# Query projection of the differential attention computed channel-major, with the query RMS factor moved into the softmax scale

A Trainium2 kernel in Tile, reviewed for correctness before it was run.

## The reference

~~~python
import math
import jax, jax.numpy as jnp
from jax import lax
import numpy as np
D_MODEL = 1024
BATCH = 1
SEQ = 1024
DEPTH = 1
DA_HEADS = 4
DA_QK_DIM = 64
DA_V_DIM = 2 * DA_QK_DIM
DA_QK_WIDTH = DA_HEADS * 2 * DA_QK_DIM
DA_WIDTH = DA_HEADS * DA_V_DIM
DN_HEADS = 4
DN_K_DIM = 128
DN_V_DIM = 128
DN_WIDTH = DN_HEADS * DN_V_DIM
DN_QKV_WIDTH = DN_HEADS * (2 * DN_K_DIM + DN_V_DIM)
CONV_WIDTH = 4
CHUNK = 64
MIX_WIDTH = DA_WIDTH + DN_WIDTH
D_FF = 4 * D_MODEL
Q_BLOCK = 128
EPS = 1e-6
IN_WIDTH = 2 * DA_QK_WIDTH + DA_WIDTH + DN_QKV_WIDTH + DN_WIDTH + 2 * DN_HEADS
SPLIT_1 = DA_QK_WIDTH
SPLIT_2 = SPLIT_1 + DA_QK_WIDTH
SPLIT_3 = SPLIT_2 + DA_WIDTH
SPLIT_4 = SPLIT_3 + DN_QKV_WIDTH
SPLIT_5 = SPLIT_4 + DN_WIDTH
SPLIT_6 = SPLIT_5 + DN_HEADS
kernel_name = "hymba_diffattn_gdn_sqrelu"
def rms_norm(x, w):
    xf = x.astype(jnp.float32)
    y = xf * lax.rsqrt(jnp.mean(xf * xf, axis=-1, keepdims=True) + EPS)
    return (y * w.astype(jnp.float32)).astype(x.dtype)
def l2_norm(x):
    xf = x.astype(jnp.float32)
    return xf * lax.rsqrt(jnp.sum(xf * xf, axis=-1, keepdims=True) + EPS)
def diff_attention(q, k, v, lam):
    B, S = q.shape[0], q.shape[1]
    nb = S // Q_BLOCK
    scale = DA_QK_DIM ** -0.5
    k_pos = jnp.arange(S)
    q_blocks = jnp.moveaxis(q.reshape(B, nb, Q_BLOCK, DA_HEADS, 2, DA_QK_DIM), 1, 0)
    starts = jnp.arange(nb) * Q_BLOCK
    def block(args):
        qb, start = args
        s = jnp.einsum('bqhcd,bkhcd->bhcqk', qb, k,
                       preferred_element_type=jnp.float32) * scale
        causal = (start + jnp.arange(Q_BLOCK))[:, None] >= k_pos[None, :]
        s = jnp.where(causal, s, jnp.finfo(jnp.float32).min)
        p = jax.nn.softmax(s, axis=-1)
        a = p[:, :, 0] - lam * p[:, :, 1]
        return jnp.einsum('bhqk,bkhe->bqhe', a.astype(v.dtype), v)
    out = lax.map(block, (q_blocks, starts))
    return jnp.moveaxis(out, 0, 1).reshape(B, S, DA_HEADS, DA_V_DIM)
def causal_conv_silu(x, w):
    C = x.shape[-1]
    y = lax.conv_general_dilated(
        x, w[:, None, :].astype(x.dtype), window_strides=(1,),
        padding=[(CONV_WIDTH - 1, 0)], dimension_numbers=('NWC', 'WIO', 'NWC'),
        feature_group_count=C)
    return jax.nn.silu(y)
def gated_delta_rule(q, k, v, g, beta):
    B, S, H, Dk = k.shape
    Dv = v.shape[-1]
    n = S // CHUNK
    def chunks(t):
        t = jnp.moveaxis(t.astype(jnp.float32), 2, 1)
        return t.reshape((B, H, n, CHUNK) + t.shape[3:])
    q, k, v, g, beta = (chunks(q * Dk ** -0.5), chunks(k), chunks(v), chunks(g), chunks(beta))
    g = jnp.cumsum(g, axis=-1)
    tri = jnp.tril(jnp.ones((CHUNK, CHUNK), dtype=bool))
    strict = jnp.tril(jnp.ones((CHUNK, CHUNK), dtype=bool), -1)
    gdiff = g[..., :, None] - g[..., None, :]
    decay = jnp.where(tri, jnp.exp(jnp.where(tri, gdiff, 0.0)), 0.0)
    k_beta = k * beta[..., None]
    v_beta = v * beta[..., None]
    Lmat = jnp.where(strict, jnp.einsum('bhncd,bhnjd->bhncj', k_beta, k) * decay, 0.0)
    rhs = jnp.concatenate([v_beta, k_beta * jnp.exp(g)[..., None]], axis=-1)
    sol = lax.linalg.triangular_solve(Lmat, rhs, left_side=True, lower=True, unit_diagonal=True)
    u, w = sol[..., :Dv], sol[..., Dv:]
    qk = jnp.where(tri, jnp.einsum('bhncd,bhnjd->bhncj', q, k) * decay, 0.0)
    xs = tuple(jnp.moveaxis(t, 2, 0) for t in (q, k, u, w, qk, g))
    def step(state, inp):
        q_c, k_c, u_c, w_c, qk_c, g_c = inp
        v_new = u_c - jnp.einsum('bhcd,bhde->bhce', w_c, state)
        o = (jnp.einsum('bhcd,bhde->bhce', q_c * jnp.exp(g_c)[..., None], state)
             + jnp.einsum('bhcj,bhje->bhce', qk_c, v_new))
        g_last = g_c[..., -1]
        k_dec = k_c * jnp.exp(g_last[..., None] - g_c)[..., None]
        state = state * jnp.exp(g_last)[..., None, None] + jnp.einsum('bhcd,bhce->bhde', k_dec, v_new)
        return state, o
    state0 = jnp.zeros((B, H, Dk, Dv), jnp.float32)
    _, o = lax.scan(step, state0, xs)
    o = jnp.moveaxis(o, 0, 2).reshape(B, H, S, Dv)
    return jnp.moveaxis(o, 1, 2)
def setup_inputs(seed: int = 0) -> dict:
    key = jax.random.key(seed)
    ks = jax.random.split(key, 20)
    f32 = jnp.float32
    nrm = lambda k, shape, s: jax.random.normal(k, shape, f32) * s
    dt = jnp.exp(jax.random.uniform(ks[12], (DEPTH, DN_HEADS), f32, math.log(1e-3), math.log(1e-1)))
    return {
        "x": jax.random.normal(ks[0], (BATCH, SEQ, D_MODEL), f32),
        "norm1_w": 1.0 + nrm(ks[1], (DEPTH, D_MODEL), 0.02),
        "w_in": nrm(ks[2], (DEPTH, D_MODEL, IN_WIDTH), D_MODEL ** -0.5),
        "lambda_q1": nrm(ks[3], (DEPTH, DA_QK_DIM), 0.1),
        "lambda_k1": nrm(ks[4], (DEPTH, DA_QK_DIM), 0.1),
        "lambda_q2": nrm(ks[5], (DEPTH, DA_QK_DIM), 0.1),
        "lambda_k2": nrm(ks[6], (DEPTH, DA_QK_DIM), 0.1),
        "q_norm_w": 1.0 + nrm(ks[7], (DEPTH, DA_QK_DIM), 0.02),
        "k_norm_w": 1.0 + nrm(ks[8], (DEPTH, DA_QK_DIM), 0.02),
        "da_out_norm_w": 1.0 + nrm(ks[9], (DEPTH, DA_V_DIM), 0.02),
        "conv_w": nrm(ks[10], (DEPTH, CONV_WIDTH, DN_QKV_WIDTH), CONV_WIDTH ** -0.5),
        "A_log": jnp.log(jax.random.uniform(ks[11], (DEPTH, DN_HEADS), f32, 1.0, 16.0)),
        "dt_bias": dt + jnp.log(-jnp.expm1(-dt)),
        "dn_out_norm_w": 1.0 + nrm(ks[13], (DEPTH, DN_V_DIM), 0.02),
        "w_out": nrm(ks[14], (DEPTH, MIX_WIDTH, D_MODEL), MIX_WIDTH ** -0.5),
        "norm2_w": 1.0 + nrm(ks[15], (DEPTH, D_MODEL), 0.02),
        "w_up": nrm(ks[16], (DEPTH, D_MODEL, D_FF), D_MODEL ** -0.5),
        "w_down": nrm(ks[17], (DEPTH, D_FF, D_MODEL), D_FF ** -0.5),
    }
def reference(x, norm1_w, w_in, lambda_q1, lambda_k1, lambda_q2, lambda_k2, q_norm_w, k_norm_w,
              da_out_norm_w, conv_w, A_log, dt_bias, dn_out_norm_w, w_out, norm2_w, w_up, w_down):
    B, S = x.shape[0], x.shape[1]
    for l in range(DEPTH):
        h = rms_norm(x, norm1_w[l])
        proj = h @ w_in[l]
        da_q, da_k, da_v, dn_qkv, dn_z, dn_a, dn_b = jnp.split(
            proj, [SPLIT_1, SPLIT_2, SPLIT_3, SPLIT_4, SPLIT_5, SPLIT_6], axis=-1)
        da_q = rms_norm(da_q.reshape(B, S, DA_HEADS, 2, DA_QK_DIM), q_norm_w[l])
        da_k = rms_norm(da_k.reshape(B, S, DA_HEADS, 2, DA_QK_DIM), k_norm_w[l])
        da_v = da_v.reshape(B, S, DA_HEADS, DA_V_DIM)
        lam_init = 0.8 - 0.6 * math.exp(-0.3 * l)
        lam = (jnp.exp(jnp.sum(lambda_q1[l].astype(jnp.float32) * lambda_k1[l].astype(jnp.float32)))
               - jnp.exp(jnp.sum(lambda_q2[l].astype(jnp.float32) * lambda_k2[l].astype(jnp.float32)))
               + lam_init)
        da_o = diff_attention(da_q, da_k, da_v, lam)
        da_o = rms_norm(da_o, da_out_norm_w[l]) * (1.0 - lam_init)
        dn_qkv = causal_conv_silu(dn_qkv, conv_w[l])
        dn_q, dn_k, dn_v = jnp.split(dn_qkv, [DN_HEADS * DN_K_DIM, 2 * DN_HEADS * DN_K_DIM], axis=-1)
        dn_q = l2_norm(dn_q.reshape(B, S, DN_HEADS, DN_K_DIM))
        dn_k = l2_norm(dn_k.reshape(B, S, DN_HEADS, DN_K_DIM))
        dn_v = dn_v.reshape(B, S, DN_HEADS, DN_V_DIM)
        beta = jax.nn.sigmoid(dn_b.astype(jnp.float32))
        g = -jnp.exp(A_log[l].astype(jnp.float32)) * jax.nn.softplus(
            dn_a.astype(jnp.float32) + dt_bias[l].astype(jnp.float32))
        dn_o = gated_delta_rule(dn_q, dn_k, dn_v, g, beta).astype(x.dtype)
        dn_o = rms_norm(dn_o, dn_out_norm_w[l]) * jax.nn.silu(dn_z.reshape(B, S, DN_HEADS, DN_V_DIM))
        mix = jnp.concatenate([da_o.reshape(B, S, DA_WIDTH), dn_o.reshape(B, S, DN_WIDTH)], axis=-1)
        x = x + mix @ w_out[l]
        h = rms_norm(x, norm2_w[l])
        x = x + jnp.square(jax.nn.relu(h @ w_up[l])) @ w_down[l]
    return x
_drawn_inputs = setup_inputs
def setup_inputs(seed=0):
    import zlib
    import numpy as np
    out = dict(_drawn_inputs(seed))
    spreads = {}
    factors = {'lambda_q1': 4.156,
     'lambda_k1': 3.019,
     'lambda_q2': 8.0,
     'q_norm_w': 5.334,
     'k_norm_w': 5.876,
     'da_out_norm_w': 5.063,
     'dn_out_norm_w': 7.342,
     'norm2_w': 3.504}
    for name, (base, spread) in spreads.items():
        noise = np.random.default_rng([zlib.crc32(name.encode()), seed]).standard_normal(out[name].shape)
        drawn = base * np.exp(spread * noise) if base else spread * noise
        out[name] = __import__('jax').numpy.asarray(drawn.astype(out[name].dtype))
    for name, factor in factors.items():
        out[name] = (out[name] * factor).astype(out[name].dtype)
    return out
~~~

## The kernel before

This version passed the check below.

Parts that the change does not touch are left out, as marked.

~~~python
import math
from contextlib import ExitStack
import concourse.bass as bass
import concourse.tile as tile
from concourse import mybir
from concourse.masks import make_identity
from concourse._compat import with_exitstack
F32 = mybir.dt.float32
F32R = mybir.dt.float32r
BF16 = mybir.dt.bfloat16
AF = mybir.ActivationFunctionType
ALU = mybir.AluOpType
AX = mybir.AxisListType
PSUM = bass.MemoryType.PSUM
DRAM = bass.MemoryType.DRAM
P = 128
SEQ = 1024
DM = 1024
KB = DM // P
NT = SEQ // P
HEADS = 4
DQK = 64
FF = 4096
EPS = 1e-6
LAM_INIT = 0.8 - 0.6 * math.exp(0.0)
UC = 260
MARGIN = 0.25
SCAN_START = 18000.0
MIX_T = 5000.0
TURN_T = 1500.0
HEAD_T = 4500.0
DMA_T = 2500.0
AHEAD = 2
class Interleave:
    HOP = 180.0
    def __init__(self):
        self.now, self.held, self.queue, self.streams, self.count = 0.0, {}, {}, [], 0
    def add(self, prio, gen, delay=0.0, res=None):
        self.streams.append([prio, self.count, gen, self.now + delay, res])
        self.count += 1
        self.streams.sort(key=lambda x: x[:2])
    def pe(self, ns):
        self.now += ns
    def slot(self, eng, t, ns):
# ... lines 45 to 71 left out
    def run(self):
        while self.streams:
# ... lines 74 to 81 left out
            except StopIteration:
                self.streams.remove(x)
def act(n, accum=False):
    return "S", 55.0 + 0.83 * n + (93.0 if accum else 0.0)
def vec(n, extra=0.0):
    return "V", 68.0 + 1.045 * n + extra
def powr(n):
# ... lines 89 to 96 left out
):
    nc = tc.nc
    V, S, G, T = nc.vector, nc.scalar, nc.gpsimd, nc.tensor
# ... lines 100 to 103 left out
    const = ctx.enter_context(tc.tile_pool(name="const", bufs=1))
    dram = ctx.enter_context(tc.tile_pool(name="dram", bufs=1, space=DRAM))
    hpool = ctx.enter_context(tc.tile_pool(name="hpool", bufs=1))
    wctx = ctx.enter_context(ExitStack())
    wpool = wctx.enter_context(tc.tile_pool(name="wpool", bufs=1, side="right"))
    whpool = wctx.enter_context(tc.tile_pool(name="whpool", bufs=1, side="right"))
    FORMS = {"wraw": (wpool, [P, 2 * UC], F32, 2), "wL0": (wpool, [P, KB * UC], F32R, 1),
             "wL1": (wpool, [P, KB * UC], F32R, 1), "wH0": (whpool, [P, KB * UC], F32R, 1),
             "wH1": (whpool, [P, KB * UC], F32R, 1), "nss": (whpool, [P, 2], F32, 2), "nr": (whpool, [P, 1], F32, 2),
             "nrt": (whpool, [P, 1], F32, 4)}
    ahead, turns = {}, {"wH": 0, "wL": 0}
    def laid(tag):
# ... lines 116 to 118 left out
        return pool.tile(shape, dt, tag=tag, name=tag, bufs=bufs)
# ... lines 120 to 123 left out
    for tag in ("wraw", "wL0", 0, 1, 2, "wL1", "padL", "wH0", "nss", "nr", "nrt", 3, "wH1", "padH"):
        if tag in FORMS:
            ahead[tag] = laid(tag)
        elif tag in range(4):
            smalls.append((wpool, whpool)[tag // 3].tile([P, 32], F32, name=f"small{tag}"))
        else:
            (wpool if tag == "padL" else whpool).tile([P, 8 if tag == "padL" else 80], F32, name=tag)
    zg_d = dram.tile([NT, P, 512], F32, name="zg_d")
    park_d = dram.tile([HEADS, NT, P, 5, P], F32, name="park_d")
    mixn_d = dram.tile([NT, P, 512], F32, name="mixn_d")
    mixa_d = dram.tile([NT, P, 256], F32, name="mixa_d")
    fsx_d = dram.tile([P, 1024], F32, name="fsx_d")
    fsg_d = dram.tile([P, 1024], F32, name="fsg_d")
    qk_d = dram.tile([2, 2, NT, P, 2, 2 * P], F32, name="qk_d")
    v_d = dram.tile([2, NT, P, 2, P], F32, name="v_d")
    acc_d = dram.tile([NT, P, DM], F32, name="acc_d")
    ud = {i: dram.tile([FF // 512, P, 2, 512], F32, name=f"ud{i}") for i in range(1, 8)}
    hH = hpool.tile([P, KB, SEQ], F32R, name="hH")
    hL = hpool.tile([P, KB, SEQ], F32R, name="hL")
    def load_unit(src, k0=0, nk=KB):
        width = src.shape[-1]
        wh, wl = staged("wH"), staged("wL")
        wh = wh[:, :nk * width].rearrange("p (k c) -> p k c", k=nk)
        wl = wl[:, :nk * width].rearrange("p (k c) -> p k c", k=nk)
        st = 2 * UC // width
        for k in range(0, nk, st):
            raw = laid("wraw")[:, :st * width].rearrange("p (k c) -> p k c", k=st)
            nc.sync.dma_start(raw, src[:, k0 + k:k0 + k + st, :])
            S.copy(wh[:, k:k + st, :], raw)
            V.tensor_tensor(wl[:, k:k + st, :], raw, wh[:, k:k + st, :].bitcast(F32), ALU.subtract)
        return wh, wl
    class Quarters:
        def __init__(self):
            self.loads, self.raws, self.rounds, self.steps = [], [], [], {}
        def plan(self, src, k0=0, nk=KB):
            st = nk // 4
            self.loads += [src[:, k0 + k:k0 + k + st, :] for k in range(0, nk, st)]
        def load(self, later=False):
            if not self.loads:
                return
            src = self.loads.pop(0)
            t = laid("wraw")[:, :512].rearrange("p (k c) -> p k c", k=src.shape[1])
            with tc.issue_after(newest["SP"].ins) if later and "SP" in newest else ExitStack():
                nc.sync.dma_start(t, src)
            self.raws.append(t)
# ... lines 169 to 175 left out
        def begin(self, dsts, n=0):
# ... lines 177 to 184 left out
            self.n = n
        def block(self):
            f = self.steps.pop(self.n, None)
            self.n += 1
# ... lines 189 to 218 left out
    ident = const.tile([P, P], F32, name="ident")
    make_identity(nc, ident)
    neghalf = const.tile([P, 32], F32, name="neghalf")
    V.memset(neghalf, -0.5)
    poshalf = const.tile([P, 4], F32, name="poshalf")
    V.memset(poshalf, 0.5)
    def rstd(o, ss, scale, eps, pool, tag, n):
        t = pool.tile([P, n], F32, tag=tag, name=tag) if pool else laid(tag)
# ... lines 227 to 243 left out
    pj = pctx.enter_context(tc.tile_pool(name="pj", bufs=2, space=PSUM))
    p1ctx = ctx.enter_context(ExitStack())
    ph = p1ctx.enter_context(tc.tile_pool(name="ph", bufs=2, space=PSUM, side="right"))
    pm = p1ctx.enter_context(tc.tile_pool(name="pm", bufs=2, space=PSUM, side="right"))
    pt_ = p1ctx.enter_context(tc.tile_pool(name="pt_", bufs=2, space=PSUM, side="right"))
    spctx = ExitStack()
    sp = spctx.enter_context(tc.tile_pool(name="sp", bufs=1, reuse_waits="tile"))
    gpctx = ExitStack()
    gp = gpctx.enter_context(tc.tile_pool(name="gp", bufs=1))
    n1ctx = ExitStack()
    n1 = n1ctx.enter_context(tc.tile_pool(name="n1", bufs=1, side="right"))
    ab = const.tile([P, NT, 8], F32, name="ab")
    def z_unit():
        ops = [staged(t).rearrange("p (k c) -> p k c", k=KB) for t in ("wH", "wL")]
        raws = []
        for k in range(0, KB, 2):
            raw = n1.tile([P, 2 * UC], F32, tag="wraw", name="wraw", bufs=8)
# ... lines 261 to 263 left out
    w1c = n1.tile([P, KB], F32, name="w1c")
    nc.scalar.dma_start(w1c, w1_cols)
    cuts = (slice(0, 4), slice(4, 8))
    def load_xT(tb, parts=1):
        xTs[tb] = n1.tile([P, KB, P], F32, tag="xT", name="xT", bufs=6)
# ... lines 269 to 271 left out
    def load_x(tb):
        xts[tb] = n1.tile([P, DM], F32, tag="xt", name="xt", bufs=5)
# ... lines 274 to 286 left out
    dnw4 = n1.tile([P, 4, P], F32, name="dnw4")
# ... lines 288 to 296 left out
    def z_mm(tb, u, pool=pj, tag="pj", mid=None, at=2):
        ps = pool.tile([P, 512], F32, tag=tag, name="ps_z")
# ... lines 299 to 307 left out
    def z_raw(tb, u, pool, tag, mid=None, at=2):
        ps = pool.tile([P, 512], F32, tag=tag, name="ps_z")
# ... lines 310 to 314 left out
    def z_gate(tb, u, ps, raw=False):
        n = UC if u == 0 else 252
        th = n1.tile([P, UC], F32, tag="zth", name="zth", bufs=2)
        zg = n1.tile([P, UC], F32, tag="zg", name="zg", bufs=7)
        y = ps
        if raw:
            y = n1.tile([P, UC], F32, tag="zy", name="zy", bufs=1)
# ... lines 322 to 339 left out
    def z_square(tb):
        ss = n1.tile([P, 1], F32, tag="nss", name="nss", bufs=4)
        S.activation(xts[tb], xts[tb], AF.Square, accum_out=ss)
        sums[tb] = ss
    def z_root(tb):
        r = roots[tb] = n1.tile([P, 1], F32, name=f"nr{tb}")
        rstd(r, sums[tb], 1.0 / DM, EPS, n1, "nrt", 1)
    def z_diag(tb):
        diags[tb] = n1.tile([P, P], F32, tag="dg", name="dg", bufs=4)
        S.activation(diags[tb], ident, AF.Copy, scale=roots[tb])
    def z_spread(tb):
        ps = pm.tile([P, 512], F32, tag="pm", name="ps_r")
# ... lines 352 to 369 left out
    ones = gp.tile([P, P], F32, name="ones")
    V.memset(ones, 1.0)
    tri = sp.tile([P, P], F32, name="tri")
    gt_f = gp.tile([P, P], F32, name="gt_f")
    blk = gp.tile([P, P], F32, name="blk")
    caus_f = gp.tile([P, P], F32, name="caus_f")
# ... lines 376 to 386 left out
    with tc.manual_schedule(engines={T.engine, V.engine, S.engine, G.engine}):
        pw = pm.tile([P, 512], F32, tag="pm", name="ps_w")
# ... lines 389 to 462 left out
    identb = const.tile([P, P], BF16, name="identb")
    V.tensor_copy(identb, ident)
    gt_r = gp.tile([P, P], F32R, name="gt_r")
    V.tensor_copy(gt_r, gt_f)
    caus = const.tile([P, P], BF16, name="caus")
    V.tensor_copy(caus, caus_f)
    rows = gp.tile([50, P], F32, name="rows")
# ... lines 470 to 473 left out
    pv = const.tile([P, 50], F32, name="pv")
    ps = ph.tile([P, 512], F32, tag="ph", name="ps_pv")
    T.transpose(ps[:, :50], rows, ident[:50, :50])
    V.tensor_copy(pv, ps[:, :50])
    qw = const.tile([P, 1], F32, name="qw")
    V.tensor_scalar(qw, pv[:, 48:49], DQK ** -0.5, None, ALU.mult)
    kw = pv[:, 49:50]
    lamt = gp.tile([P, 4, DQK], F32, name="lamt")
    for i, lv in enumerate((lambda_q1, lambda_k1, lambda_q2, lambda_k2)):
        nc.sync.dma_start(lamt[:, i, :], lv.partition_broadcast(P))
    lamp = gp.tile([P, 2, DQK], F32, name="lamp")
    lamv = lamt.rearrange("p (a b) d -> p a b d", b=2)
    V.tensor_tensor(lamp, lamv[:, :, 0, :], lamv[:, :, 1, :], ALU.mult)
    lams = gp.tile([P, 2], F32, name="lams")
    V.tensor_reduce(lams, lamp, axis=AX.X, op=ALU.add)
    S.activation(lams, lams, AF.Exp)
    nlam = const.tile([P, 1], F32, name="nlam")
    V.tensor_tensor(nlam, lams[:, 1:2], lams[:, 0:1], ALU.subtract)
    V.tensor_scalar(nlam, nlam, -LAM_INIT, None, ALU.add)
    dawb = const.tile([P, P], F32, name="dawb")
# ... lines 494 to 498 left out
    c32 = lambda name: sp.tile([P, 32], F32, name=name)
    beta, gg, neg_eg, eg, elast, ediff = (c32(n) for n in ("beta", "gg", "neg_eg", "eg", "elast", "ediff"))
    alog = gp.tile([P, 4], F32, name="alog")
    nc.sync.dma_start(alog, A_log.partition_broadcast(P))
    dtb = gp.tile([P, 4], F32, name="dtb")
# ... lines 504 to 509 left out
    ea = gp.tile([P, 4], F32, name="ea")
    S.activation(ea, alog, AF.Exp)
    behind.close()
    n32 = lambda name: gp.tile([P, 32], F32, name=name)
# ... lines 514 to 530 left out
    gghr = sp.tile([P, 32], F32R, name="gghr")
    gglr = sp.tile([P, 32], F32R, name="gglr")
# ... lines 533 to 535 left out
    ps = ph.tile([P, 512], F32, tag="ph", name="ps_g")
    T.matmul(ps[:, 0:32], tri, gg, start=True, stop=True)
    T.matmul(ps[:, 32:64], ones, gg, start=True, stop=True)
    cg = gp.tile([P, 64], F32, name="cg")
# ... lines 540 to 547 left out
    sf = s1ctx.enter_context(tc.tile_pool(name="sf", bufs=1, reuse_waits="tile", side="right"))
    sa = s1ctx.enter_context(tc.tile_pool(name="sa", bufs=1, reuse_waits="tile", side="right"))
    fx = sf.tile([P, 1024], F32, name="fx")
    fg = sf.tile([P, 1024], F32, name="fg")
    ft = sf.tile([P, 256], F32, name="ft")
    G.memset(fg, 0.0)
    G.memset(fg[:, ::33], 1.0)
    def ta(name, bufs, dt=F32):
        return sa.tile([P, 512], dt, tag=name, name=name, bufs=bufs)
    ssq, ssk, rq, bp, kds, vsc = smalls + [sp.tile([P, 32], F32, name=n) for n in ("kds", "vsc")]
    rvs = ssk
    cps = [sa.tile([P, 1028], F32, name=f"cp{i}") for i in range(2)]
    for cp in cps:
        V.memset(cp[:, 0:3], 0.0)
    def dn_proj(kind):
        for pr in range(2):
            with tc.issue_after(x_last.ins) if kind == 1 and pr == 0 else ExitStack():
                w = load_unit(w_units[6 + 2 * kind + pr])
            for hl in range(2):
# ... lines 567 to 569 left out
                for hf in range(2):
                    ps = pj.tile([P, 512], F32, tag="pj", name="ps_dn")
# ... lines 572 to 594 left out
    def park(h, hf, slot, src):
        nc.sync.dma_start(park_d[h, 4 * hf:4 * hf + 4, :, slot, :].rearrange("c p d -> p c d"), v4(src))
    def put_blocks(dst, src):
        for a in range(4):
            s = slice(32 * a, 32 * a + 32)
            nc.sync.dma_start(dst[:, s].rearrange("(b s) r -> s b r", s=32),
                              src[s].rearrange("s (b r) -> s b r", r=32))
    def get_blocks(dst, src):
        k = dst.shape[1] // P
        src = src.rearrange("(a s) (k b r) -> b s k a r", s=32, k=k, r=32)
# ... lines 605 to 612 left out
    def transposed(src):
        ps = pt_.tile([P, 512], F32, tag="pt", name="ps_t")
# ... lines 615 to 617 left out
    def gram(l, r):
        ps = pm.tile([P, 512], F32, tag="pm", name="ps_m")
# ... lines 620 to 624 left out
    for h in range(HEADS):
        for hf in range(2):
# ... lines 627 to 631 left out
            pse = ph.tile([P, 512], F32, tag="ph", name="ps_e")
# ... lines 633 to 636 left out
            dtm = sa.tile([P, 512], F32, name=f"dtm{h}{hf}")
# ... lines 638 to 653 left out
    for h, hf, y, th in skew(dn_proj(1)):
# ... lines 655 to 663 left out
        sk = sp.tile([P, 4], F32, tag="sk", name="sk", bufs=2)
        V.tensor_scalar(sk, cols4(ssk, h, hf), 4.0 * EPS, None, ALU.add)
        r2 = sp.tile([P, 4], F32, tag="r2", name="r2", bufs=2)
# ... lines 667 to 669 left out
        L = sp.tile([P, 512], F32, tag="lw", name="lt", bufs=10)
# ... lines 671 to 683 left out
    for i in range(HEADS):
        gb = sf.tile([P, 512], F32, name=f"gb{i}")
        G.memset(gb, 0.0)
        gbs.append(gb)
    W = {}
    def horner(hs, hf):
        pb, z = {}, {}
        for h in hs:
# ... lines 692 to 696 left out
            z[h] = sp.tile([P, 512], F32, tag="lw", name="W", bufs=10)
            V.transpose(z[h], gb)
        for h in hs:
            ps = ph.tile([P, 512], F32, tag="ph", name="ps_p")
# ... lines 701 to 703 left out
            pb[h] = sf.tile([P, 512], F32, tag="pb", name="pb", bufs=2)
            V.tensor_tensor(v4(pb[h])[:, :, 0:96], v4(ps)[:, :, 0:96], bc_mask(blk)[:, :, 0:96], ALU.mult)
        for m in (96, 64, 32):
            for h in hs:
                ps = ph.tile([P, 512], F32, tag="ph", name="ps_h")
# ... lines 709 to 751 left out
    p1ctx.close()
    right = dict(reuse_waits="tile", side="right")
    left = dict(reuse_waits="tile")
    s2ctx = ExitStack()
    pA = s2ctx.enter_context(tc.tile_pool(name="pA", bufs=1, space=PSUM, **left))
    pB = s2ctx.enter_context(tc.tile_pool(name="pB", bufs=1, space=PSUM, **left))
    sb = s2ctx.enter_context(tc.tile_pool(name="sb", bufs=1, **left))
    qctx = ctx.enter_context(ExitStack())
    actx = ctx.enter_context(ExitStack())
    bctx = ctx.enter_context(ExitStack())
    ae = actx.enter_context(tc.tile_pool(name="ae", bufs=4, **right))
    dctx = ctx.enter_context(ExitStack())
    ap = dctx.enter_context(tc.tile_pool(name="ap", bufs=1, **right))
    sdctx = ExitStack()
    sd = sdctx.enter_context(tc.tile_pool(name="sd", bufs=1, **right))
    px = qctx.enter_context(tc.tile_pool(name="px", bufs=1, space=PSUM, **right))
    scctx = ctx.enter_context(ExitStack())
    qsc = scctx.enter_context(tc.tile_pool(name="qsc", bufs=1, space=PSUM, **right))
    flow = Interleave()
    MK = 512 + P
    mk = ap.tile([P, MK], BF16, name="mk")
    V.memset(mk[:, 0:512], 0.0)
    V.tensor_copy(mk[:, 512:MK], caus)
    def bank_tile(pool, res, name):
        return pool.tile([P, 512], F32, tag=f"{res[0]}{res[1]}", name=name)
    state = dict(scan=False, da=0, proj=False, xs=0, turned=0, mixed=0, attn=False, free=False, out=False)
    pools, T_ops = {}, []
    tctx, tpctx, pfctx = ExitStack(), ExitStack(), ExitStack()
    HF = (slice(0, 64), slice(64, 128))
    MM, TR = 219.0, 110.0
    def unit_time(eng="V", rate=610.0):
        done = []
        for i in range(4):
            start = flow.now if i < 2 else done[i - 2]
            done.append(flow.chain(("S", 520.0), (eng, rate), start=start + DMA_T))
        return done
    def scan():
        St = {}
        psA = pA.tile([P, 512], F32, name="ps_A")
        PA = {h: psA[:, h * P:(h + 1) * P] for h in range(HEADS)}
        def load(c):
            pka = sb.tile([P, HEADS, 3, P], F32, tag="pka", name="pka", bufs=2)
# ... lines 794 to 797 left out
        for c in range(NT):
            pk, rr_, yy = nxt, {}, {}
            if c > 0:
                for h in range(HEADS):
                    T.matmul(PA[h], pk[:, h, 0, :], St[h], start=True, stop=True)
                for h in range(HEADS):
                    i = cidx(h, c)
                    rr_[h] = sb.tile([P, P], F32, tag="sr", name="sr", bufs=4)
# ... lines 806 to 814 left out
            y4 = sb.tile([P, 512], F32, tag="sy", name="sy", bufs=2)
# ... lines 816 to 825 left out
            if c < NT - 1:
                for h in range(HEADS):
                    i = cidx(h, c)
                    Sn = sb.tile([P, P], F32, tag=f"S{h}", name=f"S{h}", bufs=2)
# ... lines 830 to 838 left out
    def scan_out(c, Sold, yy):
        pkb = {}
        for h in range(HEADS):
            pkb[h] = sb.tile([P, 2, P], F32, tag="pkb", name="pkb", bufs=5)
            nc.sync.dma_start(pkb[h], park_d[h, c, :, 3:5, :])
        zgt = sb.tile([P, 512], F32, tag="zgt", name="zgt", bufs=1)
        nc.sync.dma_start(zgt, zg_d[c])
        oc = sb.tile([P, 512], F32, tag="oc", name="oc", bufs=2)
        so = sb.tile([P, 4], F32, tag="so", name="so", bufs=2)
        osq = sb.tile([P, P], F32, tag="osq", name="osq", bufs=1)
        yield flow.now + 2500, "pB"
        if c > 0:
            o1 = pB.tile([P, 512], F32, tag="pB", name="ps_o1")
# ... lines 852 to 857 left out
        o2 = pB.tile([P, 512], F32, tag="pB", name="ps_o2")
# ... lines 859 to 867 left out
        f = sb.tile([P, 4], F32, tag="of", name="of", bufs=2)
        rstd(f, so, 1.0 / P, EPS, sb, "oft", 4)
        V.tensor_tensor(f, f, rq[:, c::8], ALU.mult)
        for h in range(HEADS):
            hs = slice(h * P, (h + 1) * P)
            V.scalar_tensor_tensor(zgt[:, hs], oc[:, hs], f[:, h:h + 1], zgt[:, hs], ALU.mult, ALU.mult)
        V.transpose(oc, zgt)
        nc.gpsimd.dma_start(mixn_d[c], oc)
        flow.pe(4 * MM)
        t = flow.chain(vec(512))
        flow.hold("pB", t)
        flow.chain(*[act(P, True)] * 4, vec(4), powr(4), vec(4), *[vec(P, 60)] * 4, vec(512, 100), start=t)
        if c == NT - 1:
            s2ctx.close()
            spctx.close()
            mp = ctx.enter_context(tc.tile_pool(name="mp", bufs=1, **left))
            pools["mp"] = mp
            for tb in tiles:
                accs[tb] = row_tile("acc")
            pools["a2"] = bctx.enter_context(tc.tile_pool(name="a2", bufs=1, **left))
            pools["be"] = bctx.enter_context(tc.tile_pool(name="be", bufs=2, **left))
            pools["rsc"] = scctx.enter_context(tc.tile_pool(name="rsc", bufs=1, space=PSUM, **right))
            state["scan"] = True
    def row_tile(name):
        return pools["mp"].tile([P, DM], F32, tag="row", name=name, bufs=8)
    def prefetch_x():
        if state["scan"] and state["xs"] < NT and state["units"] >= 4 * NT:
            tb = state["xs"]
            state["xs"] += 1
            with tc.issue_after(newest["SP"].ins):
                nc.sync.dma_start(accs[tb], x2[tb * P:(tb + 1) * P, :])
    late, accs, over = [], {}, set()
    def da_turns():
        for i in range(4 * NT):
            while not late:
                yield flow.now + 50, None
            g, kind, tb, qn, t = late[0]
            r = yield from flow.bank("px", at=t)
            late.pop(0)
            pt = bank_tile(px, r, "ps_qkt")
            T.transpose(pt[:, 0:P], qn[:, 0:P], ident)
            T.transpose(pt[:, P:2 * P], qn[:, P:2 * P], ident)
            qa = sd.tile([P, 2, 256], F32R, tag="qa", name="qa", bufs=2)
            wv = qw if kind == 0 else kw
            S.activation(qa[:, 0, :], pt[:, 0:256], AF.Copy, scale=wv)
            V.scalar_tensor_tensor(qa[:, 1, :], pt[:, 0:256], wv, qa[:, 0, :].bitcast(F32), ALU.mult, ALU.subtract)
            st = nc.gpsimd.dma_start(qk_d[g, kind, tb], qa.bitcast(F32))
            if g == 1:
                prefetch_x()
            flow.pe(2 * TR)
            flow.hold(r, flow.chain(act(256), vec(256, 60)))
            state["turned"] += 1
    def da_units():
        todo = [(g, kind) for g in range(2) for kind in (1, 0, 2)]
        w = load_unit(w_units[2 * todo[0][1] + todo[0][0]]), unit_time()
        for g, kind in todo[1:]:
            quarters.plan(w_units[2 * kind + g])
        for k0 in (4, 0):
            for n in range(2):
                quarters.plan(w_halves[n], k0, 4)
        quarters.load()
        quarters.load()
        freed = [0.0, 0.0]
        n = 0
        for i, (g, kind) in enumerate(todo):
            (wh, wl), wt = w
            for j in range(NT):
                tb = NT - 1 - j if i == len(todo) - 1 else j
                if j == 0:
                    if i + 1 < len(todo):
                        w = quarters.unit(256, KB)
                    else:
                        pre.append(quarters.unit(512, 4))
                sl = slice(tb * P, (tb + 1) * P)
                yield max(freed[n % 2], wt[0] if j == 0 else 0.0), None
                ps = pj.tile([P, 512], F32, tag="pj", name="ps_qk")
                for k in range(KB):
                    T.matmul(ps[:, :256], hH[:, k, sl], wh[:, k, :], start=(k == 0), stop=False)
                    T.matmul(ps[:, :256], hH[:, k, sl], wl[:, k, :], start=False, stop=False)
                    T.matmul(ps[:, :256], hL[:, k, sl], wh[:, k, :], start=False, stop=(k == KB - 1))
                    if k % 2 == 1:
                        flow.pe(6 * TR)
                        if k < KB - 1:
                            yield wt[k // 2 + 1], None
                while len(late) > 3:
                    yield flow.now + 50, None
                qn = sd.tile([P, 256], F32, tag="qn", name="qn", bufs=4)
                if kind == 2:
                    newest["ACT"] = S.copy(qn, ps[:, :256])
                    st = nc.gpsimd.dma_start(v_d[g, tb], qn.rearrange("p (h e) -> p h e", h=2))
                    if g == 1:
                        prefetch_x()
                    freed[n % 2] = flow.chain(act(256))
                else:
                    sq = ps[:, 256:512]
                    S.activation(sq, ps[:, :256], AF.Square)
                    newest["ACT"] = S.copy(qn, ps[:, :256])
                    sn = sd.tile([P, 4], F32, tag="sn", name="sn", bufs=2)
                    V.tensor_reduce(sn, sq.rearrange("p (a d) -> p a d", d=DQK), axis=AX.X, op=ALU.add)
                    rn = sd.tile([P, 4], F32, tag="rn", name="rn", bufs=2)
                    rstd(rn, sn, 1.0 / DQK, EPS, sd, "rnt", 4)
                    qv = qn.rearrange("p (a d) -> p a d", d=DQK)
                    V.tensor_tensor(qv, qv, rn.unsqueeze(2).broadcast_to([P, 4, DQK]), ALU.mult)
                    t = flow.chain(act(256))
                    flow.chain(act(256), start=t - flow.HOP)
                    freed[n % 2] = t = flow.chain(vec(256), start=t - flow.HOP)
                    t = flow.chain(vec(4), powr(4), vec(256), start=t - flow.HOP) + TURN_T
                    late.append((g, kind, tb, qn, t))
                quarters.block()
                if i == len(todo) - 1:
                    over.add(tb)
                n += 1
                state["units"] = n
            if kind == 2:
                while state["turned"] < 2 * NT * (g + 1):
                    yield flow.now + 50, None
                state["da"] = g + 1
                state["da_t"] = flow.now + 3000
        sdctx.close()
        pctx.close()
        state["proj"] = True
    def load_head(h, pool):
        KS = []
        for m in range(2):
            k = pool.tile([P, SEQ], F32R, tag=f"KS{m}", name=f"KS{m}")
            for s in range(2):
                nc.sync.dma_start(k[HF[s]].bitcast(F32).rearrange("p (b t) -> p b t", t=P),
                                  qk_d[h // 2, 1, :, HF[h % 2], s, m * P:(m + 1) * P].rearrange("b p t -> p b t"))
            KS.append(k)
        return KS
    def load_v(h, pool):
        vt = pool.tile([P, NT, P], F32, tag="vt", name="vt")
        nc.sync.dma_start(vt, v_d[h // 2, :, :, h % 2, :].rearrange("t p e -> p t e"))
        return vt
    def load_q(h, tb):
        qa = ap.tile([P, 2, P], F32R, tag="qa", name="qa", bufs=2)
        qb = ap.tile([P, 2, P], F32R, tag="qb", name="qb", bufs=2)
        for s in range(2):
            src = qk_d[h // 2, 0, tb, HF[h % 2], s, :]
            nc.sync.dma_start(qa[HF[s]].bitcast(F32).rearrange("p m t -> p (m t)"), src)
            newest["SP"] = nc.sync.dma_start(qb[HF[1 - s]].bitcast(F32).rearrange("p m t -> p (m t)"), src)
        return qa, qb
    order = [(0, t) for t in range(NT)] + [(1, t) for t in range(NT)]
    order += [(h, t) for t in reversed(range(NT)) for h in (2, 3)]
    ready = []
    def scores():
        heads, npe, nsc = {}, 0, 0
        while state["da"] < 1:
            yield flow.now + 300, None
        yield flow.now + HEAD_T, None
# ... lines 1018 to 1020 left out
        for u, (h, tb) in enumerate(order):
            if u >= NT - 3 and 1 not in heads and state["scan"] or h == 1 and 1 not in heads:
                while not state["scan"]:
                    yield flow.now + 300, None
                with tc.issue_after(newest["SP"].ins):
                    heads[1] = load_head(1, pools["a2"]), load_v(1, pools["a2"])
                if h == 1:
                    yield flow.now + 5000, None
            if h == 2 and h not in heads:
                while state["turned"] < 3 * NT:
                    yield flow.now + 300, None
                ks = load_head(2, ap), load_head(3, pools["a2"])
                while state["da"] < 2:
                    yield flow.now + 300, None
                q = load_q(h, tb)
# ... lines 1036 to 1038 left out
            if q is None:
                q = load_q(h, tb)
                yield flow.now + 3000, None
            while u < 2 * NT and u > 2 + 0.4 * (state["units"] - 3 * NT) and not state["proj"]:
                yield flow.now + 100, None
            while len(ready) > (AHEAD if state["scan"] else 0):
                yield flow.now + 100, None
            KS, vt = heads[h]
            qa, qb = q
            n = (tb + 1) * P
            npc = 1 if n <= 512 else 2
            pl = n // npc
            pe, ssum = [], ap.tile([P, 2], F32, tag="ssum", name="ssum", bufs=4)
            mx = ap.tile([P, 2], F32, tag="mx", name="mx", bufs=4)
            for m in range(2):
                nsc += 1
                if state["scan"] and nsc % 2:
                    name, sc = "rsc", pools["rsc"]
                else:
                    name, sc = "qsc", qsc
                yield 0, name
                sc = sc.tile([P, 1024], F32, tag="sc", name="ps_sc")
                for pc in range(npc):
                    o = sc[:, 512 * pc:512 * pc + pl]
                    ks = KS[m][:, pc * pl:(pc + 1) * pl]
                    T.matmul(o, qa[:, m, :], ks, start=True, stop=False)
                    T.matmul(o, qb[:, m, :], ks, start=False, stop=True)
                npe += 1
                ep = pools["be"] if state["scan"] and npe % 3 == 0 else ae
                e = ep.tile([P, SEQ], F32, tag="pexp", name="pexp")
                scv, ev, mv = sc[:, :n], e[:, :n], mk[:, MK - n:]
                if npc == 2:
                    scv = sc.rearrange("p (a b) -> p a b", b=512)[:, :, :pl]
                    ev = ev.rearrange("p (a b) -> p a b", a=2)
                    mv = bass.AP(mk.tensor, mk.offset, [[MK, P], [MK - pl, 2], [1, pl]])
                V.tensor_tensor_reduce(ev, scv, mv, -1.0, 3.0e38, ALU.add, ALU.min, mx[:, m:m + 1])
                S.activation(e[:, :n], e[:, :n], AF.Exp, scale=-1.0, bias=mx[:, m:m + 1],
                             accum_out=ssum[:, m:m + 1])
                flow.pe(2 * max(n / 2.4, 110.0))
                t = flow.chain(vec(n, 60))
                flow.hold(name, t)
                t = flow.chain(act(n, True), start=t - flow.HOP)
                pe.append(e)
            ri = ap.tile([P, 2], F32, tag="ri", name="ri", bufs=4)
            V.reciprocal(ri, ssum)
            cf = ap.tile([P, 1], F32, tag="cf", name="cf", bufs=4)
            V.scalar_tensor_tensor(cf, ssum[:, 0:1], nlam, ri[:, 1:2], ALU.mult, ALU.mult)
            V.scalar_tensor_tensor(pe[0][:, :n], pe[1][:, :n], cf, pe[0][:, :n], ALU.mult, ALU.add)
            t = flow.chain(vec(10), vec(1, 60), vec(n, 100), start=t - flow.HOP)
            if u + 1 < len(order) and order[u + 1][0] // 2 < state["da"]:
                q = load_q(*order[u + 1])
            ready.append((h, tb, pe[0], ri, vt, t))
    def values():
        for _ in order:
            while not ready or ready[0][5] > flow.now:
                yield (flow.now + 100 if not ready else ready[0][5]), None
            h, tb, pe, ri, vt, _t = ready[0]
            if h == 2:
                while "ax" not in pools or len(rows_of) + len([x for x in loads if not x[3]]) > 1:
                    yield flow.now + 50, None
                rows_of[tb] = pools["ax"].tile([P, 512], F32, tag="mx", name="mx", bufs=2)
                get_blocks(rows_of[tb][:, 0:256], mixa_d[tb])
            ats = []
            for g in range(0, tb + 1, 4):
                r = yield from flow.bank("px")
                ng = min(4, tb + 1 - g)
                pt = bank_tile(px, r, "ps_at")
                for j in range(ng):
                    T.transpose(pt[:, j * P:(j + 1) * P], pe[:, (g + j) * P:(g + j + 1) * P], ident)
                at = ap.tile([P, 512], F32, tag="at", name="at", bufs=2)
                newest["ACT"] = S.copy(at[:, :ng * P], pt[:, :ng * P])
                ats.append(at)
                if g + 4 > tb:
# ... lines 1112 to 1120 left out
            if h < 2:
                om = ap.tile([P, P], F32, tag="om", name="om", bufs=2)
            else:
                om = rows_of[tb][:, h * P:(h + 1) * P]
            sq = ap.tile([P, P], F32, tag="osq2", name="osq2", bufs=1)
            so = ap.tile([P, 1], F32, tag="so2", name="so2", bufs=2)
            S.copy(om, po[:, :P])
            S.activation(sq, om, AF.Square, scale=ri[:, 0:1], accum_out=so)
            f = ap.tile([P, 1], F32, tag="of2", name="of2", bufs=2)
# ... lines 1130 to 1170 left out
    def mix_loads():
        while not (pre and state["scan"]):
            yield flow.now + 200, None
        for i, t in enumerate(tiles):
            while i >= 2 + state["mixed"]:
                yield flow.now + 50, None
            mt = pools["a2"].tile([P, 512], F32, tag="mt", name="mt", bufs=2)
# ... lines 1178 to 1180 left out
    def mixed():
# ... lines 1182 to 1198 left out
        pools["tp"] = tp = tpctx.enter_context(tc.tile_pool(name="tp", bufs=1, **left))
        for i in range(3):
            T_ops.append([tp.tile([P, 4, 512], F32R, tag=f"T{i}{x}", name=f"T{i}{x}") for x in "hl"])
        pools["uz"] = tpctx.enter_context(tc.tile_pool(name="uz", bufs=1, **left))
        pools["te"] = te = tctx.enter_context(tc.tile_pool(name="te", bufs=1, **left))
        pools["w2b"] = te.tile([P, DM], F32, name="w2b1")
        nc.sync.dma_start(pools["w2b"], norm2_w.partition_broadcast(P))
        xz = qctx.enter_context(tc.tile_pool(name="xz", bufs=1, space=PSUM, **right))
        banks["X0"] = xz.tile([P, 2, 512], F32, name="X0")
        banks["Y"] = xz.tile([P, 2, 512], F32, name="Y")
        state["free"] = True
    def outproj():
        while not (state["proj"] and state["scan"]):
            yield flow.now + 200, None
        aw = dctx.enter_context(tc.tile_pool(name="aw", bufs=1, **right))
        w2b0 = aw.tile([P, DM], F32, name="w2b0")
        pools["ax"] = dctx.enter_context(tc.tile_pool(name="ax", bufs=1, **right))
        pools["pf"] = pf = pfctx.enter_context(tc.tile_pool(name="pf", bufs=1, space=PSUM, **left))
        def half(kh, w, n, tb):
            sl = slice(tb * P, (tb + 1) * P)
            (wh, wl), wt = w
# ... lines 1220 to 1235 left out
        def norm2(tb, pos):
            w2b = pools["w2b"] if state["free"] else w2b0
            hn = ae.tile([P, SEQ], F32, tag="pexp", name="hn2")
# ... lines 1239 to 1305 left out
        ups["ua1"] = tpctx.enter_context(tc.tile_pool(name="ua1", bufs=1, **left))
        banks["X1"] = qctx.enter_context(tc.tile_pool(name="pl", bufs=1, space=PSUM, **left)).tile(
# ... lines 1308 to 1310 left out
    k1, k2, tok1, tok2 = slice(0, 4), slice(4, 8), slice(512, 1024), slice(0, 512)
    def split(dst, src):
        S.copy(dst[0], src)
        V.tensor_tensor(dst[1], src, dst[0].bitcast(F32), ALU.subtract)
# ... lines 1315 to 1385 left out
    H_OPS = {1: (hH[:, k1, tok1], hL[:, k1, tok1]), 2: (hH[:, k2, tok1], hL[:, k2, tok1]),
# ... lines 1387 to 1415 left out
    def read_first():
        a0 = pools["uz"].tile([P, 2, 512], F32, tag="ua0", name="ua0")
# ... lines 1418 to 1443 left out
    octx.enter_context(tc.tile_pool(name="pad", bufs=1, **right)).tile([P, 40], F32, name="pad")
    op_ = octx.enter_context(tc.tile_pool(name="op", bufs=1, **right))
    uctx = ctx.enter_context(ExitStack())
    for name, cx, tags in (("ur0", tpctx, []), ("up1", uctx, ["b", "s4"]), ("up0", uctx, ["ud", "c", "s3"])):
        pool = cx.enter_context(tc.tile_pool(name=name, bufs=1, **left))
        ups.update((tag, pool) for tag in tags)
        if not tags:
            ur0 = pool.tile([P, 4, 512], F32, name="ur0")
    ups["ua0"] = pools["uz"]
    X = [banks["X0"], banks["X1"]]
    Y, Z = banks["Y"], banks["Z"]
    H_OPS.update({6: T_ops[0], 7: T_ops[1], 4: T_ops[2]})
    NG = FF // 512
    CH = {1: "a", 2: "b", 5: "c", 6: "c", 3: "b", 7: "c", 4: "d"}
    WS = {5: ("c", "c", "d", ALU.add), 6: ("c", "c", "a", ALU.subtract), 3: ("b", "b", "c", ALU.subtract),
# ... lines 1459 to 1469 left out
    def operand(src):
        o = [op_.tile([P, 4, 256], F32R, tag="op", name="op", bufs=5) for _ in range(2)]
        split(o, src)
        return o
    def u_tile(g, n):
        tag = f"ua{g % 2}" if n == "a" else "ud" if n == "d" else n
        u[g][n] = ups[tag].tile([P, 2, 512], F32, tag=tag, name=tag, bufs=2 if n == "d" else 1)
# ... lines 1477 to 1488 left out
    def rounded(g, i):
        early[g, i] = [op_.tile([P, 4, 256], F32R, tag="op", name="op", bufs=5) for _ in range(2)]
# ... lines 1491 to 1596 left out
    ur = ctx.enter_context(tc.tile_pool(name="ur", bufs=1, **right))
# ... lines 1598 to 1601 left out
    NK = FF // 2048
# ... lines 1603 to 1606 left out
    urs = [ur0] + [ur.tile([P, 4, 512], F32, name=f"ur{i}") for i in (1, 2)]
    wds = [{} for _ in range(NK)]
    W_AT = dict(a=(0, lo), b=(0, hi), d=(1, hi), c=(1, lo))
    halves = [(kg, i, s) for kg in range(NK) for i in (1, 5, 6, 3, 7, 2, 4) for s in range(2)]
    def dn_raw(kg, n, s):
        h, cs = W_AT[n]
        if n == "c":
            t = pools["uc"].tile([P, 4, 512], F32, tag=f"c{s}", name="dw")
        else:
            t = pools["tp"].tile([P, 4, 512], F32, tag=f"T{'abd'.index(n)}{'hl'[s]}", name="dw")
# ... lines 1617 to 1626 left out
    def load_acc(tbs):
        for tb in tbs:
            nc.sync.dma_start(accs[tb], acc_d[tb])
    def split4(dst, src):
        for j in (0, 2):
            split([x[:, j:j + 2] for x in dst], src[:, j:j + 2])
# ... lines 1633 to 1669 left out
    pools["uc"] = tpctx.enter_context(tc.tile_pool(name="uc", bufs=1, **left))
    urs.append(pools["uc"].tile([P, 4, 512], F32, name="ur3"))
# ... lines 1672 to 1676 left out
    for kg in range(NK):
        wd = wds[kg]
        def both(dst, l, r):
            for s in range(2):
                V.tensor_tensor(wd[dst][s], wd[l][s], wd[r][s], ALU.subtract)
# ... lines 1682 to 1702 left out
_INS = ['x', 'x_cols', 'w1_cols', 'w_z', 'w_units', 'lambda_q1', 'lambda_k1', 'lambda_q2', 'lambda_k2', 'q_norm_w', 'k_norm_w',
        'da_out_norm_w', 'conv_w', 'A_log', 'dt_bias', 'dn_out_norm_w', 'w_halves', 'norm2_w', 'w_up', 'w_down']
_OUTS = [((1, 1024, 1024), 'float32')]
# ... lines 1706 to 1716 left out
def kernel(**inputs):
# ... lines 1718 to 1725 left out
    for name in _INS:
        a = _np.ascontiguousarray(inputs[name])
        arrays[f"in_{name}_dram"] = a
        args.append(nc.dram_tensor(f"in_{name}_dram", a.shape, _mybir.dt.from_np(a.dtype), kind="ExternalInput").ap())
    for i, (shape, dtype) in enumerate(_OUTS):
        dt = _mybir.dt.from_np(_np.dtype(dtype))
        args.append(nc.dram_tensor(f"out_{i}_dram", shape, dt, kind="ExternalOutput").ap())
# ... lines 1733 to 1738 left out
~~~

## The change

The query units are projected with the weights as the stationary operand, so the result arrives with channels on partitions and needs no normalisation pass, PE transpose or second PSUM trip. The per-token sums of squares come from a VectorE block transpose and a reduce, are regrouped by token through a small DRAM tile, and become a negated inverse root per query. That root is then applied as the per-partition `scale` of the exponential, with the row maximum multiplied by the same factor. Keys keep the old path in a DRAM tile of their own.

~~~diff
--- before.py
+++ after.py
@@ -133,9 +133,11 @@
     mixn_d = dram.tile([NT, P, 512], F32, name="mixn_d")
     mixa_d = dram.tile([NT, P, 256], F32, name="mixa_d")
     fsx_d = dram.tile([P, 1024], F32, name="fsx_d")
     fsg_d = dram.tile([P, 1024], F32, name="fsg_d")
-    qk_d = dram.tile([2, 2, NT, P, 2, 2 * P], F32, name="qk_d")
+    k_d = dram.tile([2, NT, P, 2, 2 * P], F32, name="k_d")
+    q_d = dram.tile([2, 2, NT // 2, P, 2, 2 * P], F32, name="q_d")
+    rs_d = dram.tile([2, P, 4, 2 * NT], F32, name="rs_d")
     v_d = dram.tile([2, NT, P, 2, P], F32, name="v_d")
     acc_d = dram.tile([NT, P, DM], F32, name="acc_d")
     ud = {i: dram.tile([FF // 512, P, 2, 512], F32, name=f"ud{i}") for i in range(1, 8)}
     hH = hpool.tile([P, KB, SEQ], F32R, name="hH")
@@ -773,9 +775,9 @@
     V.memset(mk[:, 0:512], 0.0)
     V.tensor_copy(mk[:, 512:MK], caus)
     def bank_tile(pool, res, name):
         return pool.tile([P, 512], F32, tag=f"{res[0]}{res[1]}", name=name)
-    state = dict(scan=False, da=0, proj=False, xs=0, turned=0, mixed=0, attn=False, free=False, out=False)
+    state = dict(scan=False, units=0, da=0, proj=False, xs=0, turned=0, mixed=0, attn=False, free=False, out=False)
     pools, T_ops = {}, []
     tctx, tpctx, pfctx = ExitStack(), ExitStack(), ExitStack()
     HF = (slice(0, 64), slice(64, 128))
     MM, TR = 219.0, 110.0
@@ -895,24 +897,76 @@
             tb = state["xs"]
             state["xs"] += 1
             with tc.issue_after(newest["SP"].ins):
                 nc.sync.dma_start(accs[tb], x2[tb * P:(tb + 1) * P, :])
-    late, accs, over = [], {}, set()
+    late, accs, over, nrq = [], {}, set(), {}
+    def weighed(dst, src, wv):
+        S.activation(dst[:, 0, :], src, AF.Copy, scale=wv)
+        V.scalar_tensor_tensor(dst[:, 1, :], src, wv, dst[:, 0, :].bitcast(F32), ALU.mult, ALU.subtract)
+    def q_unit(g, wh, wl, wt, n, freed):
+        part = sd.tile([P, 4, 2, NT], F32, tag="part", name="part", bufs=1)
+        for j in range(4):
+            hf, m = j // 2, j % 2
+            sl = slice(512 * hf, 512 * hf + 512)
+            cs = slice(m * P, m * P + P)
+            yield max(freed[n % 2], wt[0] if j == 0 else 0.0), None
+            ps = pj.tile([P, 512], F32, tag="pj", name="ps_q")
+            for k in range(KB):
+                T.matmul(ps, wh[:, k, cs], hH[:, k, sl], start=(k == 0), stop=False)
+                T.matmul(ps, wh[:, k, cs], hL[:, k, sl], start=False, stop=False)
+                T.matmul(ps, wl[:, k, cs], hH[:, k, sl], start=False, stop=(k == KB - 1))
+                if k % 2 == 1:
+                    flow.pe(1360)
+                    if k == 3:
+                        quarters.block()
+                    if k < KB - 1:
+                        yield wt[k // 2 + 1] if j == 0 else 0.0, None
+            for half in range(2):
+                src = ps[:, 256 * half:256 * half + 256]
+                qa = sd.tile([P, 2, 256], F32R, tag="qa", name="qa", bufs=2)
+                weighed(qa, src, qw)
+                sq = sd.tile([P, 256], F32, tag="qn", name="qs", bufs=4)
+                newest["ACT"] = S.activation(sq, src, AF.Square)
+                nc.gpsimd.dma_start(q_d[g, m, 2 * hf + half], qa.bitcast(F32))
+                if g == 1:
+                    prefetch_x()
+                sb_ = sd.tile([P, 256], F32, tag="qn", name="qb", bufs=4)
+                V.transpose(sb_, sq)
+                b0 = 4 * hf + 2 * half
+                V.tensor_reduce(part[:, :, m, b0:b0 + 2].rearrange("p b t -> p t b"),
+                                sb_.rearrange("p (t b r) -> p t b r", b=4, r=32), axis=AX.X, op=ALU.add)
+            freed[n % 2] = flow.chain(act(256), act(256), act(256), vec(256))
+            flow.chain(vec(256), vec(256), vec(256), vec(256))
+            quarters.block()
+            n += 1
+            state["units"] += 2
+        nc.gpsimd.dma_start(rs_d[g].rearrange("p b t -> p (b t)"), part.rearrange("p b m t -> p (b m t)"))
+    def q_roots(g):
+        quads = sd.tile([P, 4, 2 * NT], F32, tag="part", name="quads", bufs=1)
+        src = rs_d[g].rearrange("(a s) b t -> b s a t", s=32)
+        for b in range(4):
+            with tc.issue_after(newest["SP"].ins) if "SP" in newest else ExitStack():
+                nc.sync.dma_start(quads[32 * b:32 * b + 32], src[b])
+        pair = quads.rearrange("p (h a) t -> p h a t", a=2)
+        r = (ssq, bp)[g]
+        nrq[g] = r.rearrange("p (h m t) -> p h m t", h=2, m=2)
+        V.tensor_tensor(r.rearrange("p (h t) -> p h t", h=2), pair[:, :, 0], pair[:, :, 1], ALU.add)
+        V.tensor_scalar(r, r, 1.0 / DQK, EPS, ALU.mult, ALU.add)
+        G.tensor_tensor(r, r, neghalf, ALU.pow)
+        V.tensor_scalar(r, r, -1.0, None, ALU.mult)
     def da_turns():
-        for i in range(4 * NT):
+        for i in range(2 * NT):
             while not late:
                 yield flow.now + 50, None
-            g, kind, tb, qn, t = late[0]
+            g, tb, qn, t = late[0]
             r = yield from flow.bank("px", at=t)
             late.pop(0)
             pt = bank_tile(px, r, "ps_qkt")
             T.transpose(pt[:, 0:P], qn[:, 0:P], ident)
             T.transpose(pt[:, P:2 * P], qn[:, P:2 * P], ident)
             qa = sd.tile([P, 2, 256], F32R, tag="qa", name="qa", bufs=2)
-            wv = qw if kind == 0 else kw
-            S.activation(qa[:, 0, :], pt[:, 0:256], AF.Copy, scale=wv)
-            V.scalar_tensor_tensor(qa[:, 1, :], pt[:, 0:256], wv, qa[:, 0, :].bitcast(F32), ALU.mult, ALU.subtract)
-            st = nc.gpsimd.dma_start(qk_d[g, kind, tb], qa.bitcast(F32))
+            weighed(qa, pt[:, 0:256], kw)
+            nc.gpsimd.dma_start(k_d[g, tb], qa.bitcast(F32))
             if g == 1:
                 prefetch_x()
             flow.pe(2 * TR)
             flow.hold(r, flow.chain(act(256), vec(256, 60)))
@@ -937,8 +991,12 @@
                     if i + 1 < len(todo):
                         w = quarters.unit(256, KB)
                     else:
                         pre.append(quarters.unit(512, 4))
+                if kind == 0:
+                    yield from q_unit(g, wh, wl, wt, n, freed)
+                    n += 4
+                    break
                 sl = slice(tb * P, (tb + 1) * P)
                 yield max(freed[n % 2], wt[0] if j == 0 else 0.0), None
                 ps = pj.tile([P, 512], F32, tag="pj", name="ps_qk")
                 for k in range(KB):
@@ -971,16 +1029,18 @@
                     t = flow.chain(act(256))
                     flow.chain(act(256), start=t - flow.HOP)
                     freed[n % 2] = t = flow.chain(vec(256), start=t - flow.HOP)
                     t = flow.chain(vec(4), powr(4), vec(256), start=t - flow.HOP) + TURN_T
-                    late.append((g, kind, tb, qn, t))
+                    late.append((g, tb, qn, t))
                 quarters.block()
                 if i == len(todo) - 1:
                     over.add(tb)
+                if kind == 2 and j == 1:
+                    q_roots(g)
                 n += 1
-                state["units"] = n
+                state["units"] += 1
             if kind == 2:
-                while state["turned"] < 2 * NT * (g + 1):
+                while state["turned"] < NT * (g + 1):
                     yield flow.now + 50, None
                 state["da"] = g + 1
                 state["da_t"] = flow.now + 3000
         sdctx.close()
@@ -991,9 +1051,9 @@
         for m in range(2):
             k = pool.tile([P, SEQ], F32R, tag=f"KS{m}", name=f"KS{m}")
             for s in range(2):
                 nc.sync.dma_start(k[HF[s]].bitcast(F32).rearrange("p (b t) -> p b t", t=P),
-                                  qk_d[h // 2, 1, :, HF[h % 2], s, m * P:(m + 1) * P].rearrange("b p t -> p b t"))
+                                  k_d[h // 2, :, HF[h % 2], s, m * P:(m + 1) * P].rearrange("b p t -> p b t"))
             KS.append(k)
         return KS
     def load_v(h, pool):
         vt = pool.tile([P, NT, P], F32, tag="vt", name="vt")
@@ -1002,11 +1062,12 @@
     def load_q(h, tb):
         qa = ap.tile([P, 2, P], F32R, tag="qa", name="qa", bufs=2)
         qb = ap.tile([P, 2, P], F32R, tag="qb", name="qb", bufs=2)
         for s in range(2):
-            src = qk_d[h // 2, 0, tb, HF[h % 2], s, :]
-            nc.sync.dma_start(qa[HF[s]].bitcast(F32).rearrange("p m t -> p (m t)"), src)
-            newest["SP"] = nc.sync.dma_start(qb[HF[1 - s]].bitcast(F32).rearrange("p m t -> p (m t)"), src)
+            c = P * (tb % 2)
+            src = q_d[h // 2, :, tb // 2, HF[h % 2], s, c:c + P].rearrange("m p t -> p m t")
+            nc.sync.dma_start(qa[HF[s]].bitcast(F32), src)
+            newest["SP"] = nc.sync.dma_start(qb[HF[1 - s]].bitcast(F32), src)
         return qa, qb
     order = [(0, t) for t in range(NT)] + [(1, t) for t in range(NT)]
     order += [(h, t) for t in reversed(range(NT)) for h in (2, 3)]
     ready = []
@@ -1026,9 +1087,9 @@
                     heads[1] = load_head(1, pools["a2"]), load_v(1, pools["a2"])
                 if h == 1:
                     yield flow.now + 5000, None
             if h == 2 and h not in heads:
-                while state["turned"] < 3 * NT:
+                while state["turned"] < 2 * NT:
                     yield flow.now + 300, None
                 ks = load_head(2, ap), load_head(3, pools["a2"])
                 while state["da"] < 2:
                     yield flow.now + 300, None
@@ -1071,14 +1132,16 @@
                     scv = sc.rearrange("p (a b) -> p a b", b=512)[:, :, :pl]
                     ev = ev.rearrange("p (a b) -> p a b", a=2)
                     mv = bass.AP(mk.tensor, mk.offset, [[MK, P], [MK - pl, 2], [1, pl]])
                 V.tensor_tensor_reduce(ev, scv, mv, -1.0, 3.0e38, ALU.add, ALU.min, mx[:, m:m + 1])
-                S.activation(e[:, :n], e[:, :n], AF.Exp, scale=-1.0, bias=mx[:, m:m + 1],
+                nr = nrq[h // 2][:, h % 2, m, tb:tb + 1]
+                V.scalar_tensor_tensor(mx[:, m:m + 1], mx[:, m:m + 1], -1.0, nr, ALU.mult, ALU.mult)
+                S.activation(e[:, :n], e[:, :n], AF.Exp, scale=nr, bias=mx[:, m:m + 1],
                              accum_out=ssum[:, m:m + 1])
                 flow.pe(2 * max(n / 2.4, 110.0))
                 t = flow.chain(vec(n, 60))
                 flow.hold(name, t)
-                t = flow.chain(act(n, True), start=t - flow.HOP)
+                t = flow.chain(vec(1), act(n, True), start=t - flow.HOP)
                 pe.append(e)
             ri = ap.tile([P, 2], F32, tag="ri", name="ri", bufs=4)
             V.reciprocal(ri, ssum)
             cf = ap.tile([P, 1], F32, tag="cf", name="cf", bufs=4)
~~~

## The check

The check is the build for the chip, then a run in the instruction-level simulator with its race detector on. The run must end, and the outputs must be finite and agree with the reference within bounds. The ways it can end:

A. it passes
B. a data race: two accesses to the same memory (SBUF, PSUM or DRAM) that nothing orders, a PSUM bank conflict among them
C. a semaphore race: a wait that different increments can meet, or an increment or clear that is not ordered with a wait and can change what the wait sees
D. deadlock or hang: instructions wait on each other for ever, whether the build finds the cycle, the simulator stops, or the run times out
E. NaN or inf turns up in an output or on the way
F. wrong values: finite, but they differ from the reference by more than the check allows
G. a read of memory that was never written or still holds another tile's data, or an access out of bounds
H. the build refuses the kernel: no space, an operand or instruction that the hardware rules do not allow, or a check of the builder such as low-precision accumulation
I. the chip stops the program with an error

## The review, before the run

**Projection.** `T.matmul(ps, wh[:, k, cs], hH[:, k, sl], ...)` gives 128 channels by 512 tokens of fp32, exactly one bank. The start and stop flags span the same three products over eight k. Banks alternate over `pj` with two buffers. Their readers (`weighed`, Square) all come earlier in the code than the matmuls that reuse the bank. ScalarE and VectorE both read this bank, and Tile orders pairs on one bank.

**Layout of q.** Channel 128m + 64(h%2) + d sits on partition 64(h%2) + d of block m, as the old transposes left it. `q_d[g, m, 2 * hf + half]` holds 256 tokens. `load_q` takes `tb // 2` and columns `P * (tb % 2)`, and `m p t -> p m t` matches the [64, 2, 128] destination. `k_d` only drops the kind index.

**Sum of squares.** `V.transpose` works in 32×32 blocks, so `sb_[32a+i, 32c+j]` is channel 32a+j of token 32c+i.
- Reducing r writes `part[32a+i, b, m, t]`. Eight reduces cover all 64 columns (m, hf, half), so nothing is left unwritten.
- `"(a s) b t -> b s a t"` puts the value on partition 32b+s, which is the token within its 128-block. The pair over `a=2` adds groups 0,1 for head 0 and 2,3 for head 1.
- `r` as (h m t) = 2·2·8 = 32 matches `nrq[h // 2][:, h % 2, m, tb:tb + 1]`.

**Softmax.** `ev` is −(s+mask) and `mx` is −max. The new `mx` is max·nr = −max·rstd. The exponent `nr*ev + mx` is therefore rstd·(s−max), at most about zero. rstd is positive and near one here, so masked entries should still vanish, though the mask constant is not shown.

**Counts.** `quarters.block()` runs twice in each of four trips, so eight per unit as before. `units` gains 2·4 = 8. `n += 4` keeps the parity of `freed`. `da_turns` makes 16 trips for 16 key tiles, and the waits become `NT * (g + 1)` and `2 * NT`. The `prefetch_x` chances stay at eight per unit. `q_roots(g)` runs before `state["da"]` reaches g+1, so `nrq` exists when scores read it.

**DRAM and shared slots.** `rs_d` is a Tile DRAM tile, so the GpSimd write and SP reads are ordered. `part` and `quads` share one slot, but part is released by its DMA and quads by the VectorE add. Each precedes the next first write.

**The `qn` tag.** `q_unit` takes `qs` and `qb` from the four `qn` slots without the `len(late) > 3` guard.
- It needs only two free slots to keep moving, so trouble requires three pending key tiles.
- The last key tile becomes due roughly 5.7 µs after its matmuls. The first query bank takes 4·1360 = 5440 ns of PE time with three yields, so earlier entries should be turned by then.
- With one left, three slots remain. The PE transposes also do not depend on the stalled query copies unless something else sits between them.

**Reuse of `ssq` and `bp`.** Both live in `wpool`/`whpool`, whose stack also holds the output-projection weights needed after attention, so they should outlive the scores. `rq`, read by `scan_out`, is not touched. If an unseen line of `scan` read `bp` or `ssq` after `q_roots`, values would be wrong. The separate tiles for g=0 and g=1 avoid overwriting roots still in use.

**Space.** `sd` grows by 256 bytes per partition. A rough sum of the visible pools lands close to the roughly 208 KiB that the Trainium skill's SBUF page gives as usable, so this cannot be closed from the shown lines.

**Instructions.** The fp32 `V.transpose`, GpSimd `pow` with `neghalf`, and ScalarE pointer scales have precedents in the passing version.

Least trust: the SBUF budget of `sd`, then the unguarded `qn` slots and the reuse of `ssq` and `bp`.

A 68%, B 2%, C 1%, D 8%, E 1%, F 9%, G 2%, H 8%, I 1%.

Forecast: A

## The result

The version passed the check. It also gave the right result on a Trainium2 chip.

## Which parts matter

Each of these was run through the same check:

- the change without its part at lines 1075 to 1080 (from `S.activation(e[:, :n], e[:, :n], AF.Exp, scale=-1.0, bias=mx[:, m:m + `) of the kernel before: passed the check

## Why

**What the runs settle.** The full change built, ended, raised no race and agreed with the reference. The change without lines 1075 to 1080 of the kernel before also passed. In that run the exponential kept `scale=-1.0` and the unscaled `mx`, so the queries were never normalised. The check therefore does not tell the right root from no root at all. The correctness of `rs_d`, `quads` and `nrq` rests on tracing, not on that pass.

**Why a missing root can pass (reasoned, not run).** The normalised activations are projected through weights of spread `D_MODEL ** -0.5`, so raw query channels have a spread near one. The mean of 64 squares then varies by about 18%, and its inverse root by about 9%. One positive factor per row keeps the order of the scores. With `q_norm_w` near 5.3 and `k_norm_w` near 5.9 the scores spread by about 30, so most rows are close to one-hot. The tolerance itself is not printed.

**The exponent.** `ev` is the negated masked score and `mx` its minimum. `nr` is minus the root, so `mx * -1.0 * nr` is minus the maximum times the root. `scale=nr` then gives the root times (score minus maximum), which is at most about zero. Dropping the final `V.tensor_scalar(r, r, -1.0, None, ALU.mult)` would make it positive for small scores and could overflow (not run).

**The regrouping.** A 32×32 block transpose leaves token 32c+i of channel group a on partition 32a+i. `"(a s) b t -> b s a t"` moves the value to partition 32b+s, and the add over `a=2` joins the two groups of one head. The eight reduces fill all 64 columns of `part`, so the DMA reads no unwritten byte. A wrong block order would give tokens each other's roots. Given the partial run, that might well pass unnoticed (not run).

**The query layout.** `q_d` holds 256 tokens per block. `tb // 2` and `c = P * (tb % 2)` pick the 128 that `load_q` needs. The queries themselves are used in both passing runs. Swapped tokens here would change which keys win, a far larger error than a missing root (not run).

**The slots.** `part` and `quads` share one slot. In code order `part` is written, read by the GpSimd DMA into `rs_d`, and only then is `quads` written and read by the add. The same order repeats for `g` of 1.

In the `qn` tag, a pending key tile is written before the `qs` and `qb` of `q_unit`, while its reader `T.transpose(pt[:, 0:P], qn[:, 0:P], ident)` may be emitted later. The waiter would then be the later `qs` or `qb` and the holder the earlier key tile. Four slots and about 5440 ns of modelled PE time per query bank leave room for `da_turns` to emit those transposes. The passing build shows that this interleaving has no cycle; a smaller `bufs` was not run.

**The counters.** `units` now starts at 0 because of `state["units"] += 1`. Four query trips add 2 each, which is 8 as before. The waits on `turned` fall to `NT * (g + 1)` and `2 * NT` because only keys are turned. An old bound of `3 * NT` would never be met with 16 turns (not run).

**Not settled.** Neither run shows that each root belongs to its token, how close the SBUF budget is, or what the change does for time.

## On a chip

The version is reported to give the right result on a Trainium2 chip, but the comparison used there is not shown, so it may be as blind to the roots as the simulator check. The Trainium skill's PSUM page says two engines that access one bank and quadrant at the same time collide with an error on the chip; in `q_unit` ScalarE and VectorE both read `ps`, and their order rests on Tile's dependencies.

## The review in hindsight

The forecast was right. Its main support was carrying one value through the whole path: channel group and token through `V.transpose`, the reduce, `rs_d` and the `a=2` add, then the signs of `ev`, `mx` and `nr` to "rstd·(s−max)". The count of `turned` closed the hangs that a miscounted bound would cause.

There is one real gap. The review writes "rstd is positive and near one here" and uses it only to argue that masked entries still vanish. The same remark suggests that a missing or misplaced root may stay within the check's bounds. The run without lines 1075 to 1080 shows this for the missing root. The chance given to F therefore did not separate mistakes the check could see, such as a wrong query layout, from mistakes it could hardly see.

The doubts about space and about the `qn` slots were left open and turned out harmless. The pass settles them for this build only.

## What to carry to other kernels

When a normalisation is moved to another place, estimate how far its factor lies from one under the test's inputs. If leaving the factor out still passes, as it did here, a pass says little about its index or its exact value. Trace the layout by hand from partition to partition, and check the sign of every term in the exponent. When work is taken off a shared pipeline, recount every counter and bound that was fed by it.
